# A change to a kernel

A Trainium2 kernel in raw Bass. Each change is traced through the code before it is run; then its result is given, and at the end why.

## The inputs

From the reference program:

~~~python
D_MODEL = 1024
BATCH = 1
SEQ = 512
DEPTH = 1
HEAD_DIM = 64
D_MIX = D_MODEL
D_MOBA = D_MIX // 2
D_RET = D_MIX - D_MOBA
N_HEADS_MOBA = D_MOBA // HEAD_DIM
N_HEADS_RET = D_RET // HEAD_DIM
N_PROJ = 3 * D_MOBA + 4 * D_RET
MOBA_BLOCK = 256
MOBA_TOPK = 3
Q_BLOCK = 128
RET_CHUNK = 256
REL_BUCKETS = 32
REL_MAX_DIST = 128
ROPE_BASE = 10000.0
D_FF = ((8 * D_MODEL // 3 + 255) // 256) * 256
CONV_WIDTH = 3
EPS = 1e-6
NEG = -1e30
kernel_name = 'hybrid_moba_retention_block'
_drawn_inputs = setup_inputs
def setup_inputs(seed: int = 0) -> dict:
    key = jax.random.key(seed)
    ks = jax.random.split(key, 12)
    L = DEPTH
    def nrm(k, shape, scale):
        return jax.random.normal(k, shape, jnp.float32) * scale
    return {
        'x': nrm(ks[0], (BATCH, SEQ, D_MODEL), 1.0),
        'norm_mix_pre': 1.0 + nrm(ks[1], (L, D_MODEL), 0.05),
        'w_in': nrm(ks[2], (L, D_MODEL, N_PROJ), D_MODEL ** -0.5),
        'rel_bias': nrm(ks[3], (REL_BUCKETS, N_HEADS_MOBA), 0.5),
        'w_out': nrm(ks[4], (L, D_MIX, D_MODEL), D_MIX ** -0.5),
        'norm_mix_post': 1.0 + nrm(ks[5], (L, D_MODEL), 0.05),
        'norm_ffn_pre': 1.0 + nrm(ks[6], (L, D_MODEL), 0.05),
        'w_up': nrm(ks[7], (L, D_MODEL, 2 * D_FF), D_MODEL ** -0.5),
        'conv_w': nrm(ks[8], (L, CONV_WIDTH, 2 * D_FF), CONV_WIDTH ** -0.5),
        'conv_b': nrm(ks[9], (L, 2 * D_FF), 0.02),
        'w_down': nrm(ks[10], (L, D_FF, D_MODEL), D_FF ** -0.5),
        'norm_ffn_post': 1.0 + nrm(ks[11], (L, D_MODEL), 0.05),
    }
def setup_inputs(seed=0):
    import zlib
    import numpy as np
    out = dict(_drawn_inputs(seed))
    spreads = {}
    factors = {'conv_b': 3.396}
    for name, (base, spread) in spreads.items():
        noise = np.random.default_rng([zlib.crc32(name.encode()), seed]).standard_normal(out[name].shape)
        drawn = base * np.exp(spread * noise) if base else spread * noise
        out[name] = __import__('jax').numpy.asarray(drawn.astype(out[name].dtype))
    for name, factor in factors.items():
        out[name] = (out[name] * factor).astype(out[name].dtype)
    return out
~~~

## The kernel

This version passes the check below. Parts that the changes do not touch are left out, as marked.

~~~python
import math
from contextlib import ExitStack
import concourse.bass as bass
import numpy as np
from concourse import mybir
F32 = mybir.dt.float32
F32R = mybir.dt.float32r
ALU = mybir.AluOpType
ACT = mybir.ActivationFunctionType
AX = mybir.AxisListType
P = 128
SEQ, D = 512, 1024
HD = 64
HEADS = 8
DMIX = HEADS * HD
PAIRS = HEADS // 2
DFF = 2816
FT = DFF // P
KT = D // P
ST = SEQ // P
EPS = 1e-6
# ... lines 22 to 24 left out
KA, QA, VA, KR, QR, VR, GR = range(7)
NU = 7
OUT0 = NU * PAIRS
UP0 = OUT0 + 2 * KT
DOWN0 = UP0 + 2 * FT
SWEEP = FT // 2
LAST_UNIT = DOWN0 + 2 * SWEEP
SLOTS = 4
def slot_of(n):
    if n < OUT0:
# ... lines 35 to 47 stand in the diff
    if POOL_FROM <= n < POOL_TO:
        return n + 1 - POOL_FROM
    return n + 1 if n < POOL_FROM else n + 1 - (POOL_TO - POOL_FROM)
def at_turn(f, n, i, per_turn):
    if isinstance(i, int):
        return f(n + i * per_turn)
    a, b = f(n + per_turn), f(n + 2 * per_turn)
    return (b - a) * i + (2 * a - b)
def window(dram, head, rows):
    return bass.AP(dram, head * VEC, [[1, P], [VEC, rows], [1, SEQ]])
def build(nc, x, norm_mix_pre, w_in, rel_bias, w_out, norm_mix_post, norm_ffn_pre, w_up,
          conv_w, conv_b, w_down, norm_ffn_post, rotary, decay, onehot, out):
    ctx = ExitStack()
    with ctx:
        def sb(name, shape, dt=F32):
            return ctx.enter_context(nc.sbuf_tensor(name, shape, dt))
        def sem(name):
            return ctx.enter_context(nc.semaphore(name))
        xs = sb("xs", [P, ST, D])
# ... lines 67 to 71 left out
        ident = sb("ident", [P, P])
# ... lines 73 to 81 left out
        neghalf = sb("neghalf", [P, 8])
        sumsq = sb("sumsq", [P, 16])
        meansq = sb("meansq", [P, 16])
        rstd = sb("rstd", [P, 16])
        osum = sb("osum", [P, 2 * ST, 2])
        negmax = sb("negmax", [P, HEADS])
        rowsum = sb("rowsum", [P, HEADS])
        rowinv = sb("rowinv", [P, HEADS])
        gsum = sb("gsum", [P, HEADS])
        gneg = sb("gneg", [P, HEADS])
        gvar = sb("gvar", [P, HEADS])
        gms = sb("gms", [P, HEADS])
        grstd = sb("grstd", [P, HEADS])
        work = sb("work", [P, 11776])
        def part(at, n):
            return work[:, at:at + n]
# ... lines 98 to 103 stand in the diff
        gate = part(4608, 512)
        rotc, rots = part(5120, 512), part(5632, 512)
        retp = part(6144, 2560).rearrange("p (h c) -> p h c", h=2)
        centered, squares = part(8704, 512), part(9216, 512)
        gated = squares
# ... lines 109 to 115 left out
        junk = part(4096, 1024)
        ojunk = part(6144, 512)
# ... lines 118 to 120 left out
        djunk = part(FT * SEQ, 512)
# ... lines 122 to 124 left out
        bank = [ctx.enter_context(nc.psum_tensor(f"bank{b}", [P, 512], F32)) for b in range(8)]
        UNIT_BANK = [0, 1, 0, 1, 0, 1, 7]
        S_BANK, T_BANK, YA_BANK, YR_BANK = (2, 3), (4, 5), 6, 7
        O_BANK = [(0, 1), (5, 6), (2, 3), (4, 7)]
        H_BANK = [(2, 3), (4, 5), (6, 7), (2, 3)] + O_BANK
        UP_BANK = [0, 1, 5, 6]
        DOWN_BANK = [(2, 3, 4, 7), (0, 1, 5, 6)]
        x_loaded = [sem(f"x_loaded{s}") for s in range(ST)]
        raw_loaded = [sem(f"raw_loaded{s}") for s in range(SLOTS)]
# ... lines 134 to 148 left out
        sq_done, ms_done, rstd_done = sem("sq_done"), sem("ms_done"), sem("rstd_done")
        h_rows, h_turned = sem("h_rows"), sem("h_turned")
        h_hi, h_lo = sem("h_hi"), sem("h_lo")
        w_hi, w_lo, w_lo_pool, unit_done = sem("w_hi"), sem("w_lo"), sem("w_lo_pool"), sem("unit_done")
        def lo_sem(n):
            return w_lo_pool if POOL_FROM <= n < POOL_TO else w_lo
        evacuated = sem("evacuated")
        swapped, cos_done, sin_done, rotated = sem("swapped"), sem("cos_done"), sem("sin_done"), sem("rotated")
        gate_tanh, gate_sigmoid, gate_ready = sem("gate_tanh"), sem("gate_sigmoid"), sem("gate_ready")
        aq_double, rq_double = sem("aq_double"), sem("rq_double")
# ... lines 159 to 165 stand in the diff
        r_sum, r_neg, r_centered, r_sq = sem("r_sum"), sem("r_neg"), sem("r_centered"), sem("r_sq")
        r_var, r_ms, r_rstd, r_normed = sem("r_var"), sem("r_ms"), sem("r_rstd"), sem("r_normed")
        r_turned, r_gated, r_yhi, r_ylo = sem("r_turned"), sem("r_gated"), sem("r_yhi"), sem("r_ylo")
        o_rows, o_gained = sem("o_rows"), sem("o_gained")
        o_sq, o_sum, o_ms, o_rstd = sem("o_sq"), sem("o_sum"), sem("o_ms"), sem("o_rstd")
        x_added = sem("x_added")
        tap2, tap1, tap0 = sem("tap2"), sem("tap1"), sem("tap0")
        gelu_done, f_ready = sem("gelu_done"), sem("f_ready")
        f_hi, f_lo = sem("f_hi"), sem("f_lo")
        down_rows, down_gained, down_added = sem("down_rows"), sem("down_gained"), sem("down_added")
# ... lines 176 to 179 left out
        w_down_v = w_down[0].rearrange("(k p) n -> p k n", p=P)
        bias_dram = nc.dram_tensor("bias_vectors", (HEADS, VEC), F32, kind="Internal")
        def width(t):
            return P * (t + 1)
# ... lines 184 to 188 left out
        def _(sp):
            def load_x(s):
                sp.dma_start(xs[:, s, :], x[0, s * P:(s + 1) * P, :]).then_inc(x_loaded[s], 16)
            def load(n, i, per_turn, source, k_major=True):
                c = slot_of(n)
                if not (isinstance(i, int) and freed_at(n + i * per_turn) == 0):
                    m = n if isinstance(i, int) else n + per_turn
                    last_unit = freed_at(m + (i * per_turn if isinstance(i, int) else 0)) - 1
                    sp.wait_ge(lo_sem(last_unit), at_turn(lambda k: lo_count(freed_at(k) - 1), n, i, per_turn))
                    if not isinstance(i, int):
                        sp.sem_inc(load_granted, 1)
                dst = raw[:, c, :]
                if k_major:
                    dst = dst.rearrange("p (k n) -> p k n", n=source.shape[-1])
                sp.dma_start(dst, source).then_inc(raw_loaded[c], 16)
            def load_turn(i, j0=0, j1=NU):
# ... lines 205 to 212 stand in the diff
            load_x(3)
            sp.wait_ge(const_set, 2)
            sp.dma_start(relb[0:BUCKETS, :], rel_bias).then_inc(relb_loaded, 16)
            sp.dma_start(oneh, onehot).then_inc(oneh_loaded, 16)
            sp.dma_start(convrows[:, 0:3, :], conv_w[0].rearrange("j (t p) -> t j p", p=P)).then_inc(taps_loaded, 16)
            sp.dma_start(convrows[:, 3, :], conv_b[0].rearrange("(t p) -> t p", p=P)).then_inc(cbias_loaded, 16)
            load_turn(0, 2, 4)
            sp.dma_start(rot[:], rotary).then_inc(rot_loaded, 16)
            sp.dma_start(gains[:, 1, :], norm_mix_post[0].partition_broadcast(P)).then_inc(gains1_loaded, 16)
# ... lines 222 to 224 left out
            for n in range(2 * KT):
                load(OUT0 + n, 0, 0, w_out_v[:, n % KT, :], k_major=False)
            with sp.Fori(0, SWEEP) as i:
                for j in range(4):
                    side, half = j % 2, j // 2
                    load(UP0 + j, i, 4, w_up_v[:, :, bass.ds(side * DFF + half * P + i * (2 * P), P)])
# ... lines 231 to 237 stand in the diff
            for s in range(ST):
                for half in range(2):
                    sp.wait_ge(down_added, 2 * s + half + 1)
                    sp.dma_start(out[0, s * P:(s + 1) * P, half * 512:half * 512 + 512],
                                 finished(s, half)).then_inc(out_stored, 16)
            sp.wait_ge(out_stored, 16 * 2 * ST)
        @block.gpsimd
        def _(pool):
            pool.memset(neghalf[:], -0.5).then_inc(const_set, 1)
# ... lines 247 to 249 left out
            pool.memset(ident[:], 0.0).then_inc(ident_set, 1)
            pool.wait_ge(ident_set, 1)
            pool.affine_select(out=ident[:], in_=ident[:], compare_op=ALU.not_equal, fill=1.0, base=0,
# ... lines 253 to 269 stand in the diff
                pool.wait_ge(w_hi, n + 1)
                nc.gpsimd.tensor_tensor(ws[:, c, 1, :], raw[:, c, :], ws[:, c, 0, :].bitcast(F32),
                                        ALU.subtract).then_inc(w_lo_pool, 1)
            def x_rstd(s):
                pool.wait_ge(sq_done, s + 1)
                row_rstd(s, sumsq[:, s:s + 1])
            x_rstd(0)
            x_rstd(1)
            split_lo(0)
# ... lines 279 to 292 stand in the diff
            def double_keys(keys, hi, signal, i, last_lo):
                pool.wait_ge(hi, 2 * i + 1)
                pool.wait_ge(w_lo_pool, lo_count(last_lo))
                for h in range(2):
                    own, other = slice(HD * h, HD * h + HD), slice(HD * (1 - h), HD * (1 - h) + HD)
                    nc.gpsimd.tensor_copy(keys[other, h, :], keys[own, h, :]).then_inc(signal, 1)
                    pool.wait_ge(signal, 2 * i + h + 1)
            for i in range(PAIRS):
# ... lines 301 to 307 stand in the diff
                if i:
                    pool.wait_ge(r_decayed, 8 * i)
                pool.dma_start(dtab, window(decay.tensor, 2 * i, 2)).then_inc(dtab_loaded, 16)
                split_lo(NU * i + 5)
# ... lines 312 to 333 left out
        def _(pe):
# ... lines 335 to 337 left out
            def turn_rows(t):
                banks = H_BANK[t]
                pe.wait_ge(h_rows, t + 1)
                for half in range(2):
                    if t == 3:
                        pe.wait_ge(h_lo, 2)
                    for k in range(4):
                        c = (4 * half + k) * P
                        ins = nc.tensor.transpose(bank[banks[half]][:, k * P:(k + 1) * P],
                                                  hrow[:, t % 2, c:c + P], ident[:])
                    ins.then_inc(h_turned, 1)
            def column_unit(n, dst, m0, m1, part=slice(0, SEQ), finish=True):
                c = slot_of(n)
                for m in range(m0, m1):
                    k, p = divmod(m, 3)
                    cols = slice(k * P, (k + 1) * P)
                    ins = three(dst[:, part], ws[:, c, 0, cols], ws[:, c, 1, cols], hT[:, 0, k, part], hT[:, 1, k, part],
                                p, m == 0, m == 23)
                if m1 == 24 and finish:
                    ins.then_inc(unit_done, 1)
# ... lines 358 to 360 left out
            FRONT, BACK = slice(0, SEQ // 2), slice(SEQ // 2, SEQ)
# ... lines 362 to 409 left out
            def ret_turn_out(k):
                pe.wait_ge(r_normed, 1 * k + 1)
                for t in range(ST):
                    ins = nc.tensor.transpose(bank[YR_BANK][:, t * P:(t + 1) * P],
                                              centered[:, t * P:(t + 1) * P], ident[:])
                ins.then_inc(r_turned, 1)
            def moba_values(i, first):
# ... lines 417 to 420 left out
                for t in range(ST):
                    ins = nc.tensor.transpose(bank[T_BANK[1]][:, t * P:(t + 1) * P], vA[:, t * P:(t + 1) * P], ident[:])
                ins.then_inc(vA_turned, 1)
            def moba_scores(i, u, first):
                h, qt = u // 4, u % 4
# ... lines 426 to 432 left out
                rows = slice(HD * h, HD * h + HD)
                dst, tile, wide = bank[S_BANK[u % 2]][:, 0:width(qt)], slice(qt * P, (qt + 1) * P), slice(SEQ - width(qt), SEQ)
                nc.tensor.matmul(dst, qsA[:, h, tile], ksA[:, h, wide], start=True, stop=False)
# ... lines 436 to 442 stand in the diff
                    pe.wait_ge(a_probsT, 8 * i + u - 1)
                for t in range(qt + 1):
# ... lines 445 to 459 stand in the diff
                    project(i, r // 3, 8 * (r % 3), 8 * (r % 3) + 8)
                    if not first:
# ... lines 462 to 467 left out
                for u in range(12):
# ... lines 469 to 476 left out
                        moba_mix(i, u - 3, first)
                    if u < 8:
# ... lines 479 to 484 stand in the diff
            warm(4)
            turn_rows(1)
            pe.wait_ge(h_lo, 4)
            pe.wait_ge(w_lo_pool, 1)
            column_unit(0, bank[0], 0, 24, FRONT, False)
            turn_rows(2)
# ... lines 491 to 495 left out
            for j in range(4):
                ins = nc.tensor.transpose(bank[4][:, j * 2 * FT:(j + 1) * 2 * FT], convrows[:, j, :],
                                          ident[0:2 * FT, 0:2 * FT])
            ins.then_inc(conv_turned, 1)
# ... lines 500 to 503 left out
            for b, lo, hi in ((5, 0, 512), (6, 512, VEC)):
                ins = nc.tensor.matmul(bank[b][0:HEADS, 0:hi - lo], relb[:], oneh[:, lo:hi], start=True, stop=True)
# ... lines 506 to 512 left out
            def out_rows(pass_, m0, m1):
                for m in range(m0, m1):
                    k, r = divmod(m, 12)
                    n = OUT0 + pass_ * KT + k
                    s, half, p = 2 * pass_ + r // 6, r // 3 % 2, r % 3
                    if r == 0:
                        pe.wait_ge(lo_sem(n), lo_count(n))
                        if pass_ == 0 and k < PAIRS:
                            pe.wait_ge(a_ylo, k + 1)
                        if pass_ == 0 and k >= PAIRS:
                            pe.wait_ge(r_ylo, k - PAIRS + 1)
                    rows = slice(s * P, (s + 1) * P)
                    c = slot_of(n)
                    ins = three(bank[O_BANK[s][half]][:], yT[:, 0, k, rows], yT[:, 1, k, rows],
                                ws[:, c, 0, half * 512:half * 512 + 512], ws[:, c, 1, half * 512:half * 512 + 512],
                                p, k == 0 and p == 0, k == KT - 1 and p == 2)
                    if r == 11:
                        ins.then_inc(unit_done, 1)
                    if r == 5 and k == KT - 1:
                        ins.then_inc(o_rows, 1)
# ... lines 533 to 535 left out
            for r in range(10):
                if r == 0:
                    ret_values(k)
                if r >= 2:
# ... lines 540 to 568 stand in the diff
            with pe.Fori(1, SWEEP) as i:
                for j in range(4):
                    pe.wait_ge(w_lo, 4 * i + lo_count(UP0 + j))
                    pe.wait_ge(tap0, 4 * i + (j - 3))
                    column_unit(UP0 + j, bank[UP_BANK[j]], 0, 24)
            def down_product(sweep, c, kk, s, start, stop):
                cols, rows = slice(kk * 512, kk * 512 + 512), slice(s * P, (s + 1) * P)
                for p in range(3):
                    ins = three(bank[DOWN_BANK[sweep][s]][:], yT[:, 0, 2 * c + kk, rows], yT[:, 1, 2 * c + kk, rows],
                                ws[:, c, 0, cols], ws[:, c, 1, cols], p, start and p == 0, stop and p == 2)
                return ins
            def down_unit(sweep, n0, q, i, start):
                pe.wait_ge(w_lo, 2 * i + lo_count(n0 + q))
                pe.wait_ge(f_lo, 4 * i + (2 * (n0 - DOWN0 + q) + 2))
                for kk in range(2):
                    for s in range(ST):
                        ins = down_product(sweep, slot_of(n0 + q), kk, s, start and kk == 0, False)
                ins.then_inc(unit_done, 1)
            for sweep in range(2):
                first = DOWN0 + sweep * SWEEP
# ... lines 589 to 595 stand in the diff
                    for q in range(2):
# ... lines 597 to 620 stand in the diff
            def h_evacuate(t):
                banks = H_BANK[t]
                s = t % ST
                for half in range(2):
                    act.wait_ge(h_turned, 2 * t + half + 1)
                    nc.scalar.activation(hT[:, 0, 4 * half:4 * half + 4, s * P:(s + 1) * P],
                                         bank[banks[half]][:].rearrange("p (k c) -> p k c", k=4),
                                         ACT.Copy).then_inc(h_hi, 1)
# ... lines 629 to 648 stand in the diff
            for b, lo, hi in ((5, 0, 512), (6, 512, VEC)):
                nc.scalar.activation(bvec[:, lo:hi], bank[b][0:HEADS, 0:hi - lo], ACT.Copy, scale=8.0).then_inc(bvec_ready, 1)
            def stack_hi(src, keys, queries, side, signal):
                for h in range(2):
                    own = slice(HD * h, HD * h + HD)
                    if side == 0:
                        ins = nc.scalar.activation(keys[own, h, ::-1], src[own, :], ACT.Copy)
                    else:
                        ins = nc.scalar.activation(queries[own, h, :], src[own, :], ACT.Copy)
                ins.then_inc(signal, 1)
            def evacuate(i, j, dst, first):
                act.wait_ge(unit_done, at_turn(lambda n: n + 1, j, i, NU))
                nc.scalar.activation(dst, bank[UNIT_BANK[j]][:], ACT.Copy).then_inc(evacuated, 1)
            def swap_halves(i, j, first):
                act.wait_ge(unit_done, at_turn(lambda n: n + 1, j, i, NU))
                if j == QR or not first:
                    act.wait_ge(rotated, 2 * i + (j - KR))
                for b in range(4):
                    src = 32 * (b ^ 1)
                    ins = nc.scalar.activation(rots[32 * b:32 * b + 32, :], bank[UNIT_BANK[j]][src:src + 32, :], ACT.Copy)
# ... lines 669 to 672 left out
            def moba_stack(i, side, first):
                act.wait_ge(unit_done, at_turn(lambda n: n + 1, KA + side, i, NU))
# ... lines 675 to 677 left out
            def ret_stack(i, side, first):
                act.wait_ge(rotated, 2 * i + side + 1)
# ... lines 680 to 682 left out
            def mixer_turn(i, first):
                for r in range(9):
# ... lines 685 to 689 left out
                    if r == 3:
# ... lines 691 to 697 stand in the diff
                        evacuate(i, VA, vA[:, ::-1], first)
                    if u == 1:
                        if not first:
                            act.wait_ge(a_pv, 8 * i)
                        act.wait_ge(vA_turned, 1 * i + 1)
                        nc.scalar.activation(vArow, bank[T_BANK[1]][:].rearrange("p (t c) -> p t c", t=ST),
                                             ACT.Copy).then_inc(vA_ready, 1)
                    if 2 <= u < 10:
                        v = u - 2
                        w = width(v % 4)
                        act.wait_ge(a_turned, 8 * i + v + 1)
                        if v >= 2:
                            act.wait_ge(a_pv, 8 * i + v - 1)
# ... lines 711 to 723 stand in the diff
                        swap_halves(i, QR, first)
# ... lines 725 to 733 left out
                    if u == 9:
# ... lines 735 to 741 stand in the diff
            mixer_turn(0, True)
            with act.Fori(1, PAIRS) as i:
# ... lines 744 to 747 left out
            nc.scalar.activation(vRrow, bank[T_BANK[0]][:].rearrange("p (t c) -> p t c", t=ST), ACT.Copy).then_inc(vR_ready, 1)
# ... lines 749 to 755 stand in the diff
            split_hi(OUT0 + 9)
            def out_squares(s):
# ... lines 758 to 764 stand in the diff
                row_squares(ST + s)
            for k in range(KT):
                split_hi(OUT0 + KT + k + 2)
                if k == 0:
                    act.wait_ge(o_rows, 1)
                    out_squares(0)
                    act.wait_ge(unit_done, OUT0 + KT)
# ... lines 772 to 774 left out
                if k == 3:
                    x_squares(1)
                if k == 5:
                    h_evacuate(ST)
                if k == 7:
                    h_evacuate(ST + 1)
            act.wait_ge(o_rows, 2)
            out_squares(2)
# ... lines 783 to 791 stand in the diff
                t = 2 * i + ((FT if j % 2 else 0) + j // 2)
                dst = (cb if j % 2 else ca)[:, j // 2, :]
                act.wait_ge(unit_done, 4 * i + (UP0 + j + 1))
                if not first:
                    act.wait_ge(f_ready, 2 * i + (j // 2 - 1))
                def col(tap):
                    c = 2 * FT * tap + t
                    return conv[:, c:c + 1] if isinstance(c, int) else conv[:, bass.ds(c, 1)]
                nc.scalar.activation(dst, bank[UP_BANK[j]][:], ACT.Identity, scale=col(2), bias=col(3)).then_inc(tap2, 1)
                if j % 2:
                    act.wait_ge(tap0, 4 * i + j)
                    nc.scalar.activation(ca[:, j // 2, :], ca[:, j // 2, :], ACT.Gelu_apprx_tanh).then_inc(gelu_done, 1)
            def f_split_hi(n0, q, i):
                for kk in range(2):
                    k0 = 2 * ((n0 - DOWN0) % SWEEP + q) + kk
                    k = 4 * i + k0
                    src = fT[:, k, :] if isinstance(k, int) else fT[:, bass.ds(k, 1), :].rearrange("p o c -> p (o c)")
                    nc.scalar.activation(yT[:, 0, 2 * slot_of(n0 + q) + kk, :], src, ACT.Copy).then_inc(f_hi, 1)
            def down_squares(sweep):
# ... lines 811 to 822 stand in the diff
                if j >= 2:
                    split_hi(UP0 + 2 + j)
                up_post(0, j, True)
            with act.Fori(1, SWEEP - 1) as i:
                for j in range(4):
                    split_hi(UP0 + 2 + j, i, 4)
# ... lines 829 to 849 left out
        def _(dve):
            def f32(ap):
                return ap.bitcast(F32)
            def split_lo(n, i=0, per_turn=0):
                c = slot_of(n)
                dve.wait_ge(w_hi, at_turn(lambda m: m + 1, n, i, per_turn))
                nc.vector.tensor_tensor(ws[:, c, 1, :], raw[:, c, :], f32(ws[:, c, 0, :]), ALU.subtract).then_inc(w_lo, 1)
            def normed_rows(t):
                dve.wait_ge(rstd_done, t + 1)
                if t >= 2:
                    dve.wait_ge(h_turned, 2 * (t - 1))
                nc.vector.scalar_tensor_tensor(hrow[:, t % 2, :], xs[:, t % ST, :], rstd[:, t:t + 1],
                                               gains[:, 0, :], ALU.mult, ALU.mult).then_inc(h_rows, 1)
# ... lines 863 to 909 left out
            def grouped(ap):
                return ap.rearrange("p (g e) -> p g e", e=HD)
            def spread(ap):
                return ap.unsqueeze(2).to_broadcast([P, HEADS, HD])
# ... lines 914 to 921 left out
            def ret_variance(k):
                dve.wait_ge(r_sq, 1 * k + 1)
                nc.vector.tensor_reduce(gvar[:], grouped(squares), AX.X, ALU.add).then_inc(r_var, 1)
# ... lines 925 to 928 left out
            def ret_gate(k):
                dve.wait_ge(r_turned, 1 * k + 1)
                nc.vector.tensor_tensor(gated, bank[YR_BANK][:], gate, ALU.mult).then_inc(r_gated, 1)
# ... lines 932 to 938 left out
            def bias_and_max(i, u, first):
# ... lines 940 to 943 left out
                if u >= 3:
                    dve.wait_ge(a_turned, 8 * i + u - 2)
                if not first:
                    dve.sem_inc(bias_granted, 1)
# ... lines 948 to 960 stand in the diff
                nc.vector.tensor_tensor(rotc, bank[UNIT_BANK[j]][:], rot[:, 0, :], ALU.mult).then_inc(cos_done, 1)
                nc.vector.tensor_tensor(rots, rots, rot[:, 1, :], ALU.mult).then_inc(sin_done, 1)
            def mixer_turn(i, first):
                for r in range(9):
# ... lines 965 to 969 left out
                        moba_stack(i, 0)
# ... lines 971 to 978 stand in the diff
                        if u == 1:
                            ret_center(i - 1)
                        if u == 3:
                            ret_variance(i - 1)
# ... lines 983 to 985 left out
                            ret_gate(i - 1)
                        if u == 7:
                            ret_low(i - 1)
                    if u == 4:
                        rotate(i, KR)
                    if u == 6:
                        ret_stack(i, 0)
                    if u == 7:
# ... lines 994 to 999 stand in the diff
            with dve.Fori(1, PAIRS) as i:
# ... lines 1001 to 1003 left out
            for r in range(8):
                ret_decay(k, r)
                if r in (1, 3, 5, 6):
# ... lines 1007 to 1014 stand in the diff
            ret_low(k)
            split_lo(OUT0 + 9)
            def out_gain(s):
# ... lines 1018 to 1021 left out
                for half in range(2):
                    dve.wait_ge(o_sq, 2 * s + half + 1)
                    nc.vector.tensor_tensor(orow[:, s % 2, half * 512:half * 512 + 512], bank[O_BANK[s][half]][:],
                                            gains[:, 1, half * 512:half * 512 + 512], ALU.mult).then_inc(o_gained, 1)
            def out_residual(s):
                dve.wait_ge(o_rstd, s + 1)
                dve.wait_ge(o_gained, 2 * s + 2)
                for half in range(2):
                    cols = slice(half * 512, half * 512 + 512)
                    nc.vector.scalar_tensor_tensor(xs[:, s, cols], orow[:, s % 2, cols], rstd[:, 8 + s:9 + s],
                                                   xs[:, s, cols], ALU.mult, ALU.add).then_inc(x_added, 1)
            dve.wait_ge(gains2_loaded, 16)
            for k in range(KT):
# ... lines 1035 to 1043 left out
                if k == 4:
                    normed_rows(ST + 1)
# ... lines 1046 to 1049 left out
            out_gain(2)
            out_residual(2)
# ... lines 1052 to 1059 stand in the diff
            def up_post(i, j):
                t = 2 * i + ((FT if j % 2 else 0) + j // 2)
                c = (cb if j % 2 else ca)[:, j // 2, :]
                def col(tap):
                    a = 2 * FT * tap + t
                    return conv[:, a:a + 1] if isinstance(a, int) else conv[:, bass.ds(a, 1)]
                dve.wait_ge(tap2, 4 * i + (j + 1))
                nc.vector.scalar_tensor_tensor(c[:, 1:SEQ], bank[UP_BANK[j]][:, 0:SEQ - 1], col(1), c[:, 1:SEQ],
                                               ALU.mult, ALU.add).then_inc(tap1, 1)
                dve.wait_ge(tap1, 4 * i + (j + 1))
                nc.vector.scalar_tensor_tensor(c[:, 2:SEQ], bank[UP_BANK[j]][:, 0:SEQ - 2], col(0), c[:, 2:SEQ],
                                               ALU.mult, ALU.add).then_inc(tap0, 1)
# ... lines 1072 to 1078 left out
            def down_gain(half, s):
                dve.wait_ge(down_rows, ST * half + s + 1)
                if half == 0:
                    dve.wait_ge(o_sq, 2 * ST + s + 1)
                else:
                    dve.wait_ge(o_sq, 3 * ST + s + 1)
                nc.vector.tensor_tensor(finished(s, half), bank[DOWN_BANK[half][s]][:],
                                        gains[:, 1, half * 512:half * 512 + 512], ALU.mult).then_inc(down_gained, 1)
# ... lines 1087 to 1110 left out
            for sweep in range(2):
# ... lines 1112 to 1121 left out
                down_lo(first + SWEEP - 1, 0, 0)
            def down_residual(s):
                dve.wait_ge(o_rstd, ST + s + 1)
                dve.wait_ge(down_gained, ST + s + 1)
                for half in range(2):
# ... lines 1127 to 1136 stand in the diff
    ang = (np.arange(SEQ, dtype=np.float32)[None, :] * inv.astype(np.float32)[:, None]).astype(np.float64)
    cos = np.tile(np.cos(ang), (4, 1))
# ... lines 1139 to 1170 left out
~~~

## The check

Each version is built for the chip and then run in the instruction-level simulator with its race detector on. The run must end, and the outputs must be finite and agree with the reference within bounds. A version can fail by a data race, a semaphore race, a deadlock, NaN or inf, wrong values, a read of memory that it has not written, or a refusal by the build. The simulator fills memory that was never written with NaN and refuses most reads of bytes that still belong to an earlier tile. The race detector takes semaphore waits and drains, with what follows from them, as order. Queue order serves between TensorE's matmuls and transposes, except in the row-tile case below; on another engine it does not order a compute instruction's write after an earlier compute instruction's read, whatever the distance. It also counts as data races, when nothing orders them, two engines on one PSUM bank and 32-partition quadrant, reads included; two matmuls from different row tiles of one tiling mode into one bank and quadrant; and two Pool instructions in which different Q7 cores both read or both write the same 16 partitions, the cores being counted from each operand's start partition. A wait on an engine's compute instruction covers its earlier compute instructions. Most reads of SBUF or PSUM bytes last written under another tensor's name are refused, padding included.

## Change 1, to the kernel above

~~~diff
--- before.py
+++ after.py
@@ -35,13 +35,11 @@
         return n % NU % SLOTS
     if n < DOWN0:
         return (n - OUT0) % SLOTS
-    k = (n - DOWN0) % SWEEP
-    return 2 if k == SWEEP - 1 else k % 2
+    sweep, k = divmod(n - DOWN0, SWEEP)
+    return 2 if k == SWEEP - 1 else (0, 1, 3, 0)[2 * sweep + k % 2]
 def loads_of_slot(n):
     return sum(slot_of(m) == slot_of(n) for m in range(n + 1))
 def freed_at(n):
-    if n >= DOWN0 and (n - DOWN0) % SWEEP < SWEEP - 1:
-        return n - 1
     return max((m + 1 for m in range(n) if slot_of(m) == slot_of(n)), default=0)
 POOL_FROM, POOL_TO = 0, OUT0 + 2
 def lo_count(n):
@@ -98,6 +96,7 @@
         vA = part(0, 512)
         vArow = part(512, 512).rearrange("p (t c) -> p t c", t=ST)
         probs = part(1024, 1536).rearrange("p (r c) -> p r c", r=3)
+        attended = probs[:, 2, :]
         probsT = part(2560, 1024).rearrange("p (r c) -> p r c", r=2)
         vR = part(3584, 512)
         vRrow = part(4096, 512).rearrange("p (t c) -> p t c", t=ST)
@@ -159,7 +158,8 @@
         aq_hi, aq_lo, rq_hi, rq_lo = sem("aq_hi"), sem("aq_lo"), sem("rq_hi"), sem("rq_lo")
         vA_turned, vA_ready = sem("vA_turned"), sem("vA_ready")
         a_scores, a_biased, a_exp, a_inv = sem("a_scores"), sem("a_biased"), sem("a_exp"), sem("a_inv")
-        a_probs, a_turned, a_probsT, a_pv = sem("a_probs"), sem("a_turned"), sem("a_probsT"), sem("a_pv")
+        a_turned, a_probsT, a_pv = sem("a_turned"), sem("a_probsT"), sem("a_pv")
+        a_normed, a_out_turned = sem("a_normed"), sem("a_out_turned")
         a_yhi, a_ylo = sem("a_yhi"), sem("a_ylo")
         vR_turned, vR_ready = sem("vR_turned"), sem("vR_ready")
         r_scores, r_decayed, r_pv = sem("r_scores"), sem("r_decayed"), sem("r_pv")
@@ -205,8 +205,8 @@
                 for j in range(j0, j1):
                     load(j, i, NU, w_in_v[:, :, bass.ds(GROUPS[j] * DMIX + i * P, P)])
             load_x(0)
+            load_x(1)
             sp.dma_start(gains[:, 0, :], norm_mix_pre[0].partition_broadcast(P)).then_inc(gains_loaded, 16)
-            load_x(1)
             load_turn(0, 0, 1)
             load_x(2)
             load_turn(0, 1, 2)
@@ -231,7 +231,9 @@
             for sweep in range(2):
                 cols = slice(sweep * 512, sweep * 512 + 512)
                 first = DOWN0 + sweep * SWEEP
-                with sp.Fori(0, SWEEP // 2) as i:
+                for q in range(2):
+                    load(first + q, 0, 2, w_down_v[:, 2 * q:2 * q + 2, cols])
+                with sp.Fori(1, SWEEP // 2) as i:
                     for q in range(2):
                         load(first + q, i, 2, w_down_v[:, bass.ds(2 * q + 4 * i, 2), cols])
                 load(first + SWEEP - 1, 0, 0, w_down_v[:, FT - 2:FT, cols])
@@ -253,17 +255,13 @@
                                pattern=[[-1, P]], channel_multiplier=1).then_inc(ident_set, 1)
             pool.wait_ge(ident_set, 2)
             def row_rstd(t, src):
-                nc.gpsimd.tensor_scalar(meansq[:, t:t + 1], src, 1.0 / D, EPS, ALU.mult, ALU.add).then_inc(ms_done, 1)
-                pool.wait_ge(ms_done, t + 1)
-                nc.gpsimd.tensor_tensor(rstd[:, t:t + 1], meansq[:, t:t + 1], neghalf[:, 0:1], ALU.pow).then_inc(rstd_done, 1)
+                nc.gpsimd.tensor_scalar(rstd[:, t:t + 1], src, EPS, -0.5, ALU.add, ALU.pow).then_inc(rstd_done, 1)
             def out_rstd(t):
                 pool.wait_ge(o_sq, 2 * t + 2 if t < ST else 2 * ST + ST + (t - ST) + 1)
-                nc.gpsimd.tensor_tensor(meansq[:, 8 + t:9 + t], osum[:, t, 0:1], osum[:, t, 1:2], ALU.add).then_inc(o_sum, 1)
-                pool.wait_ge(o_sum, t + 1)
-                nc.gpsimd.tensor_scalar(sumsq[:, 8 + t:9 + t], meansq[:, 8 + t:9 + t], 1.0 / D, EPS,
-                                        ALU.mult, ALU.add).then_inc(o_ms, 1)
+                nc.gpsimd.tensor_scalar(meansq[:, 8 + t:9 + t], osum[:, t, 0:1], osum[:, t, 1:2], EPS,
+                                        ALU.add, ALU.add).then_inc(o_ms, 1)
                 pool.wait_ge(o_ms, t + 1)
-                nc.gpsimd.tensor_tensor(rstd[:, 8 + t:9 + t], sumsq[:, 8 + t:9 + t], neghalf[:, 0:1],
+                nc.gpsimd.tensor_tensor(rstd[:, 8 + t:9 + t], meansq[:, 8 + t:9 + t], neghalf[:, 0:1],
                                         ALU.pow).then_inc(o_rstd, 1)
             def split_lo(n):
                 c = slot_of(n)
@@ -279,14 +277,13 @@
             x_rstd(2)
             split_lo(1)
             x_rstd(3)
+            split_lo(2)
             pool.wait_ge(bvec_ready, 2)
             pool.dma_start(bias_dram[:, :], bvec[:]).then_inc(bvec_stored, 16)
             pool.wait_ge(bvec_stored, 16)
             def group_rstd(k):
                 pool.wait_ge(r_var, k + 1)
-                nc.gpsimd.tensor_scalar(gms[:], gvar[:], 1.0 / HD, EPS, ALU.mult, ALU.add).then_inc(r_ms, 1)
-                pool.wait_ge(r_ms, k + 1)
-                nc.gpsimd.tensor_tensor(grstd[:], gms[:], neghalf[:], ALU.pow).then_inc(r_rstd, 1)
+                nc.gpsimd.tensor_scalar(grstd[:], gvar[:], EPS, -0.5, ALU.add, ALU.pow).then_inc(r_rstd, 1)
             def rotary_sum(i, side):
                 pool.wait_ge(sin_done, 2 * i + side + 1)
                 nc.gpsimd.tensor_tensor(rotc, rotc, rots, ALU.add).then_inc(rotated, 1)
@@ -301,7 +298,8 @@
                 if i:
                     pool.wait_ge(a_biased, 8 * i)
                 pool.dma_start(btab, window(bias_dram, 2 * i, 2)).then_inc(btab_loaded, 16)
-                split_lo(NU * i + 2)
+                if i:
+                    split_lo(NU * i + 2)
                 split_lo(NU * i + 3)
                 double_keys(ksA, aq_hi, aq_double, i, NU * i + 3)
                 split_lo(NU * i + 4)
@@ -436,7 +434,7 @@
                 nc.tensor.matmul(dst, qsA[rows, h, tile], klA[rows, wide], start=False, stop=True).then_inc(a_scores, 1)
             def moba_turn(i, u):
                 qt = u % 4
-                pe.wait_ge(a_probs, 8 * i + u + 1)
+                pe.wait_ge(a_exp, 8 * i + u + 1)
                 if u < 2:
                     pe.wait_ge(vA_ready, 1 * i + 1)
                 else:
@@ -445,15 +443,20 @@
                     ins = nc.tensor.transpose(bank[T_BANK[u % 2]][:, t * P:(t + 1) * P],
                                               probs[:, u % 3, t * P:(t + 1) * P], ident[:])
                 ins.then_inc(a_turned, 1)
+            def moba_turn_out(i):
+                pe.wait_ge(a_normed, 1 * i + 1)
+                for t in range(ST):
+                    ins = nc.tensor.transpose(bank[YA_BANK][:, t * P:(t + 1) * P], attended[:, t * P:(t + 1) * P], ident[:])
+                ins.then_inc(a_out_turned, 1)
             def moba_mix(i, u, first):
                 h, qt = u // 4, u % 4
                 if u == 0 and not first:
                     pe.wait_ge(a_ylo, 1 * i)
                 pe.wait_ge(a_probsT, 8 * i + u + 1)
                 for t in range(qt + 1):
-                    ins = nc.tensor.matmul(bank[YA_BANK][HD * h:HD * h + HD, qt * P:(qt + 1) * P],
-                                           vArow[:, 3 - qt + t, HD * h:HD * h + HD],
-                                           probsT[:, u % 2, t * P:(t + 1) * P], start=t == 0, stop=t == qt)
+                    ins = nc.tensor.matmul(bank[YA_BANK][:, (2 * qt + h) * HD:(2 * qt + h + 1) * HD],
+                                           probsT[:, u % 2, t * P:(t + 1) * P],
+                                           vArow[:, 3 - qt + t, HD * h:HD * h + HD], start=t == 0, stop=t == qt)
                 ins.then_inc(a_pv, 1)
             def mixer_turn(i, first):
                 for r in range(6 if first else 0, 9):
@@ -479,6 +482,7 @@
                         moba_scores(i, u, first)
                     if 2 <= u < 10:
                         moba_turn(i, u - 2)
+                moba_turn_out(i)
             pe.wait_ge(ident_set, 2)
             warm(12)
             turn_rows(0)
@@ -540,29 +544,33 @@
                     ret_mix(k, r - 2)
                 if r < 8:
                     ret_scores(k, r)
-                if r == 0:
+                if r == 1:
                     pe.wait_ge(a_ylo, PAIRS)
                 out_rows(0, 5 * r, 5 * r + 5)
-            out_rows(0, 50, 84)
+            out_rows(0, 50, 77)
             ret_turn_out(k)
-            out_rows(0, 84, 96)
+            out_rows(0, 77, 96)
             pe.wait_ge(r_gated, PAIRS)
             pe.wait_ge(r_decayed, 8 * PAIRS)
             pe.wait_ge(vR_ready, PAIRS)
-            for k in range(KT):
+            for k in range(KT - 2):
                 out_rows(1, 12 * k, 12 * k + 12)
                 if k == 4:
                     turn_rows(ST)
-                if k == 6:
-                    turn_rows(ST + 1)
+            a, b = 12 * (KT - 2), 12 * (KT - 1)
+            out_rows(1, a, a + 6)
+            turn_rows(ST + 1)
+            out_rows(1, b, b + 6)
+            out_rows(1, a + 6, a + 12)
+            out_rows(1, b + 6, b + 12)
             for j in range(4):
                 if j == 0:
                     pe.wait_ge(h_lo, 2 * ST + 4)
-                if j == 3:
-                    turn_rows(ST + 2)
                 pe.wait_ge(w_lo, lo_count(UP0 + j))
-                column_unit(UP0 + j, bank[UP_BANK[j]], 0, 24, FRONT, False)
-            turn_rows(ST + 3)
+                column_unit(UP0 + j, bank[UP_BANK[j]], 0, 12, FRONT)
+                if j >= 2:
+                    turn_rows(ST + j)
+                column_unit(UP0 + j, bank[UP_BANK[j]], 12, 24, FRONT, False)
             pe.wait_ge(h_lo, 4 * ST)
             for j in range(4):
                 column_unit(UP0 + j, bank[UP_BANK[j]], 0, 24, BACK)
@@ -589,7 +597,7 @@
                 if sweep == 0:
                     pe.wait_ge(h_lo, 4 * ST)
                 else:
-                    pe.wait_ge(tap0, 2 * 2 * FT // 2)
+                    pe.wait_ge(tap0, 2 * FT)
                 for q in range(2):
                     down_unit(sweep, first, q, 0, q == 0)
                 with pe.Fori(1, SWEEP // 2 - 1) as i:
@@ -597,24 +605,23 @@
                         down_unit(sweep, first, q, i, False)
                 down_unit(sweep, first, 0, SWEEP // 2 - 1, False)
                 n = first + SWEEP - 1
-                pe.wait_ge(w_lo, lo_count(n))
-                pe.wait_ge(f_lo, 2 * (n - DOWN0) + 2)
-                for s in range(ST):
+                for m, s in ((n - 1, 0), (n - 1, 1), (n, 0), (n, 1), (n - 1, 2), (n, 2), (n - 1, 3), (n, 3)):
+                    if s == 0:
+                        pe.wait_ge(w_lo, lo_count(m))
+                        pe.wait_ge(f_lo, 2 * (m - DOWN0) + 2)
                     for kk in range(2):
-                        ins = down_product(sweep, slot_of(n - 1), kk, s, False, False)
-                    if s == ST - 1:
+                        ins = down_product(sweep, slot_of(m), kk, s, False, m == n and kk == 1)
+                    if m == n:
+                        ins.then_inc(down_rows, 1)
+                    elif s == ST - 1:
                         ins.then_inc(unit_done, 1)
-                    for kk in range(2):
-                        ins = down_product(sweep, slot_of(n), kk, s, False, kk == 1)
-                    ins.then_inc(down_rows, 1)
                 pe.wait_ge(down_rows, ST * sweep + ST)
                 pe.sem_inc(unit_done, 1)
         @block.scalar
         def _(act):
             def split_hi(n, i=0, per_turn=0):
                 c = slot_of(n)
-                act.wait_ge(raw_loaded[c], at_turn(lambda m: 16 * loads_of_slot(m), n, i, per_turn)
-                            if n < DOWN0 else 16 * (i * 1) + 16 * loads_of_slot(n))
+                act.wait_ge(raw_loaded[c], at_turn(lambda m: 16 * loads_of_slot(m), n, i, per_turn))
                 if not (isinstance(i, int) and freed_at(n + i * per_turn) == 0):
                     act.wait_ge(unit_done, at_turn(freed_at, n, i, per_turn))
                 nc.scalar.activation(ws[:, c, 0, :], raw[:, c, :], ACT.Copy).then_inc(w_hi, 1)
@@ -629,20 +636,21 @@
             def row_squares(t):
                 if t:
                     act.wait_ge(sq_done, t)
-                nc.scalar.activation(junk, xs[:, t % ST, :], ACT.Square, accum_out=sumsq[:, t:t + 1]).then_inc(sq_done, 1)
+                nc.scalar.activation(junk, xs[:, t % ST, :], ACT.Square, scale=D ** -0.5, accum_out=sumsq[:, t:t + 1]).then_inc(sq_done, 1)
             def x_in(s):
                 act.wait_ge(x_loaded[s], 16)
                 row_squares(s)
             x_in(0)
             x_in(1)
+            split_hi(0)
             h_evacuate(0)
-            split_hi(0)
+            h_evacuate(1)
             x_in(2)
-            h_evacuate(1)
             split_hi(1)
             x_in(3)
             h_evacuate(2)
             h_evacuate(3)
+            split_hi(2)
             act.wait_ge(conv_turned, 1)
             nc.scalar.activation(conv[:], bank[4][:, 0:8 * FT], ACT.Copy).then_inc(conv_ready, 1)
             act.wait_ge(bvec_made, 1)
@@ -691,7 +699,7 @@
                         moba_stack(i, 0, first)
                     if r == 6:
                         moba_stack(i, 1, first)
-                    if r % 3 == 1:
+                    if r % 3 == 1 and not (r == 1 and first):
                         split_hi(r // 3 + 2, i, NU)
                 for u in range(12):
                     if u == 0:
@@ -711,13 +719,14 @@
                         nc.scalar.activation(probsT[:, v % 2, 0:w], bank[T_BANK[v % 2]][:, 0:w],
                                              ACT.Copy).then_inc(a_probsT, 1)
                     if u < 8:
-                        w = width(u % 4)
+                        w, g = width(u % 4), 2 * (u % 4) + u // 4
                         act.wait_ge(a_biased, 8 * i + u + 1)
                         nc.scalar.activation(probs[:, u % 3, 0:w], probs[:, u % 3, 0:w], ACT.Exp, scale=-1.0,
-                                             bias=negmax[:, u:u + 1], accum_out=rowsum[:, u:u + 1]).then_inc(a_exp, 1)
+                                             bias=negmax[:, u:u + 1],
+                                             accum_out=rowsum[:, g:g + 1]).then_inc(a_exp, 1)
                     if u == 2 and not first:
                         act.wait_ge(r_centered, 1 * i)
-                        nc.scalar.activation(squares, centered, ACT.Square).then_inc(r_sq, 1)
+                        nc.scalar.activation(squares, centered, ACT.Square, scale=HD ** -0.5).then_inc(r_sq, 1)
                     if u == 3:
                         swap_halves(i, KR, first)
                     if u == 6:
@@ -735,7 +744,7 @@
                         ret_stack(i, 1, first)
                     if u % 3 == 1:
                         split_hi(u // 3 + 5, i, NU)
-                act.wait_ge(a_pv, 8 * i + 8)
+                act.wait_ge(a_out_turned, 1 * i + 1)
                 nc.scalar.activation(yT[:, 0, i, :] if isinstance(i, int)
                                      else yT[:, 0, bass.ds(i, 1), :].rearrange("p o c -> p (o c)"),
                                      bank[YA_BANK][:], ACT.Copy).then_inc(a_yhi, 1)
@@ -749,7 +758,7 @@
             for n in range(2, 8):
                 split_hi(OUT0 + n)
             act.wait_ge(r_centered, PAIRS)
-            nc.scalar.activation(squares, centered, ACT.Square).then_inc(r_sq, 1)
+            nc.scalar.activation(squares, centered, ACT.Square, scale=HD ** -0.5).then_inc(r_sq, 1)
             split_hi(OUT0 + 8)
             act.wait_ge(r_gated, PAIRS)
             nc.scalar.activation(yT[:, 0, KT - 1, :], gated, ACT.Copy).then_inc(r_yhi, 1)
@@ -758,7 +767,7 @@
                 for half in range(2):
                     if s or half:
                         act.wait_ge(o_sq, 2 * s + half)
-                    nc.scalar.activation(ojunk, bank[O_BANK[s][half]][:], ACT.Square,
+                    nc.scalar.activation(ojunk, bank[O_BANK[s][half]][:], ACT.Square, scale=D ** -0.5,
                                          accum_out=osum[:, s, half:half + 1]).then_inc(o_sq, 1)
             def x_squares(s):
                 act.wait_ge(x_added, 2 * s + 2)
@@ -783,9 +792,9 @@
             split_hi(UP0 + 2)
             act.wait_ge(unit_done, UP0)
             out_squares(3)
+            x_squares(2)
             split_hi(UP0 + 3)
-            for s in (2, 3):
-                x_squares(s)
+            x_squares(3)
             for s in (2, 3):
                 h_evacuate(ST + s)
             def up_post(i, j, first):
@@ -811,12 +820,12 @@
                 for s in range(ST):
                     act.wait_ge(down_rows, ST * sweep + s + 1)
                     act.wait_ge(o_sq, 2 * ST + ST * sweep + s)
-                    nc.scalar.activation(djunk, bank[DOWN_BANK[sweep][s]][:], ACT.Square,
+                    nc.scalar.activation(djunk, bank[DOWN_BANK[sweep][s]][:], ACT.Square, scale=D ** -0.5,
                                          accum_out=osum[:, ST + s, sweep:sweep + 1]).then_inc(o_sq, 1)
             def down_hi(n0, q, i):
                 c = slot_of(n0 + q)
                 act.wait_ge(raw_loaded[c], 16 * i + 16 * loads_of_slot(n0 + q))
-                act.wait_ge(unit_done, 2 * i + freed_at(n0 + q))
+                act.wait_ge(unit_done, at_turn(freed_at, n0 + q, i, 2))
                 nc.scalar.activation(ws[:, c, 0, :], raw[:, c, :], ACT.Copy).then_inc(w_hi, 1)
                 f_split_hi(n0, q, i)
             for j in range(4):
@@ -948,13 +957,13 @@
                 nc.vector.tensor_tensor_reduce(out=probs[:, u % 3, 0:w], in0=bank[S_BANK[u % 2]][:, 0:w],
                                                in1=btab[:, h, 0:w], scale=-0.125, scalar=3.0e38, op0=ALU.add,
                                                op1=ALU.min, accum_out=negmax[:, u:u + 1]).then_inc(a_biased, 1)
-            def normalise(i, u):
-                w = width(u % 4)
-                dve.wait_ge(a_exp, 8 * i + u + 1)
-                nc.vector.reciprocal(rowinv[:, u:u + 1], rowsum[:, u:u + 1]).then_inc(a_inv, 1)
-                dve.wait_ge(a_inv, 8 * i + u + 1)
-                nc.vector.tensor_scalar(probs[:, u % 3, 0:w], probs[:, u % 3, 0:w], rowinv[:, u:u + 1], None,
-                                        ALU.mult).then_inc(a_probs, 1)
+            def normalise(i):
+                dve.wait_ge(a_exp, 8 * i + 8)
+                nc.vector.reciprocal(rowinv[:], rowsum[:]).then_inc(a_inv, 1)
+                dve.wait_ge(a_inv, 1 * i + 1)
+                dve.wait_ge(a_pv, 8 * i + 8)
+                nc.vector.tensor_tensor(grouped(attended), grouped(bank[YA_BANK][:]), spread(rowinv[:]),
+                                        ALU.mult).then_inc(a_normed, 1)
             def rotate(i, j):
                 side = j - KR
                 dve.wait_ge(swapped, 2 * i + side + 1)
@@ -971,8 +980,6 @@
                     if r == 6:
                         moba_stack(i, 1)
                 for u in range(12):
-                    if 1 <= u < 9:
-                        normalise(i, u - 1)
                     if u < 8:
                         bias_and_max(i, u, first)
                     if not first:
@@ -994,6 +1001,7 @@
                         rotate(i, QR)
                     if u == 9:
                         ret_stack(i, 1)
+                normalise(i)
                 dve.wait_ge(a_yhi, 1 * i + 1)
                 nc.vector.tensor_tensor(y_slice(1, i), bank[YA_BANK][:], f32(y_slice(0, i)), ALU.subtract).then_inc(a_ylo, 1)
             mixer_turn(0, True)
@@ -1007,8 +1015,8 @@
                     split_lo(OUT0 + 2 + (1, 3, 5, 6).index(r))
             split_lo(OUT0 + 6)
             ret_center(k)
+            ret_variance(k)
             split_lo(OUT0 + 7)
-            ret_variance(k)
             ret_norm(k)
             split_lo(OUT0 + 8)
             ret_gate(k)
@@ -1052,8 +1060,8 @@
             split_lo(UP0 + 2)
             out_gain(3)
             out_residual(3)
+            normed_rows(ST + 2)
             split_lo(UP0 + 3)
-            normed_rows(ST + 2)
             normed_rows(ST + 3)
             h_low(ST + 2)
             h_low(ST + 3)
@@ -1127,10 +1135,8 @@
                     nc.vector.scalar_tensor_tensor(finished(s, half), finished(s, half), rstd[:, 12 + s:13 + s],
                                                    xs[:, s, half * 512:half * 512 + 512],
                                                    ALU.mult, ALU.add).then_inc(down_added, 1)
-            down_gain(1, 0)
             for s in range(ST):
-                if s + 1 < ST:
-                    down_gain(1, s + 1)
+                down_gain(1, s)
                 down_residual(s)
 def rotary_table():
     inv = np.float32(10000.0) ** (-np.arange(0, HD, 2, dtype=np.float32) / np.float32(HD))
~~~

### Trace

1. Hunks in order.
- `slot_of`/`freed_at`: down units take slots (0,1) in sweep 0, (3,0) in sweep 1, 2 for the last; the special `freed_at` goes.
- `attended = probs[:, 2, :]`; new semaphores `a_normed`, `a_out_turned`; `a_probs` goes.
- SP: `load_x(1)` earlier; the first down pair of each sweep is peeled.
- Pool: `row_rstd`, `out_rstd`, `group_rstd` shortened; `split_lo(2)` hoisted.
- PE: `moba_turn` waits on `a_exp`; `moba_turn_out` added; `moba_mix` swaps operands in bank 6; out, up and down tails reordered.
- ACT: Square scales, `rowsum` column `g`, hoisted splits, yT copy after `a_out_turned`, `x_squares(2)` earlier, `down_hi` wait.
- DVE: `normalise` once per turn; `ret_variance`, `normed_rows`, `down_gain` moved.

2. Slots by number. DOWN0 = 28+16+44 = 88. Sweep 0: 88→0, 89→1, 90→0, ..., 97→1, 98→2. Sweep 1: 99→3, 100→0, ..., 107→3, 108→0, 109→2. The last up units 84..87 hold slots 0..3. So `freed_at`: 88→85, 89→86, 90→89, 98→87, 99→88, 100→97, 101→100, 102→101, 109→99.

3. Does `at_turn` stay linear? For n=88 with symbolic i it uses f(90)=89 and f(92)=91, giving 2i+87; i=1 gives 89, i=4 gives 95 for unit 96. For n=99: 2i+98; for n=100: 2i+99. The SP peel handles i=0 with integers, since 85 and 97 break the line. If the unprinted ACT loop runs i=0 symbolically, it waits for 87, 98 or 99, all reached. In `down_hi`, `16 * i + 16 * loads_of_slot(n0 + q)` needs one load per slot per turn, which holds in both sweeps.

4. Does slot 3 put yT out of range or overwrite live data? `2 * slot_of(n0 + q) + kk` gives 6, 7 of eight chunks; their last readers are `out_rows`, long before `unit_done` 88. Unit 100 writes chunks 0, 1 after 97, that is after unit 96 has been consumed. PE reads with `2 * c + kk`, the same slot. The DVE low half is in left-out lines.

5. Down tail: order (97,0),(97,1),(98,0),(98,1),(97,2),(98,2),(97,3),(98,3). Waits on `w_lo` and `f_lo` stand at s == 0 for each m, so each unit is guarded before its first read. `unit_done` is 97 before the tail, 98 at (97,3), 99 by `sem_inc` after `down_rows` 4. Unit 98's high half asks only for 87, so no cycle. Each s has its own bank, with `start` set only on k=0; no bits are cleared mid-group.

6. `moba_mix` shapes: lhsT = probsT [128 keys, 128 queries], rhs = vArow [128, 64], output [128 queries, 64] at columns (2qt+h)*64. h=0,qt=0 is 0..63; h=1,qt=3 is 448..511. Each group runs to its end before the next `start`; the Trainium skill's PSUM page says `first_mm` clears bits, not data, so finished columns survive. After normalising, tile t holds head 0 then head 1, and its transpose puts h*64+e on partitions and t*128+q on columns, which is the old layout of bank 6.

7. Normalising: `g = 2 * (u % 4) + u // 4` matches the column group, and `spread(rowinv[:])` is [128, 8, 64]. All eight `rowsum` columns are written before `a_exp` 8i+8. The values are exp(s - max) at most 1, and deferring the division is exact algebra. There is one PSUM input, and the output is SBUF, legal on VectorE.

8. Does `attended` collide with probs row 2? Its last probs use is u=5; `a_pv` 8i+8 follows all PE turns, so the transposes of u=5 have finished. PE reads it after `a_normed`; the next DVE write to the row (u=2 of the next turn) follows DVE's wait on `a_yhi` i+1, which ACT gives only after `a_out_turned`. Within a turn, `bias_and_max` waits `a_turned` u-2 for the row three back, covering the exp too. The same chain covers `rowsum` and `negmax`.

9. Bank 6: DVE reads, `a_normed`, PE transposes, `a_out_turned`, ACT reads, `a_yhi`, DVE reads, `a_ylo`, next `moba_mix` waits `a_ylo`. Every hop has a wait. A cycle? DVE's `normalise` needs mix 7, which PE issues at u=10; PE waits for `a_normed` only after its loop. None.

10. The `a_ylo` PAIRS wait moves to r == 1. At r=0 `out_rows(0, 0, 5)` has r 0..4, so banks 0 and 1 only; banks 5 and 6 start at m=6 and m=9, after the wait at m=5. DVE's reads of banks 0 and 1 precede `normalise` in its queue, and PE has waited on `a_normed`. ACT's VR evacuation of bank 1 is a data need of `ret_values`, whose wait lines are left out. m=0 itself waits `a_ylo` 1 for yT chunk 0.

11. `ret_turn_out` at m=77 lies in k=6, before k=7 at m=84 needs `r_ylo` 4. ACT's `split_hi(OUT0 + 7)` needs `unit_done` OUT0+4, met at m=47, so `r_sq` is reachable; `ret_variance` then precedes `split_lo(OUT0 + 7)`, which PE needs only at m=84. Closed.

12. Pass 1 tail: 72..77, turn, 84..89, 78..83, 90..95. `wait lo` stands at r==0 of each k; `unit_done` comes for k=6 then k=7; `o_rows` comes at m=89, when s=2 is complete. Unit OUT0+15 reuses OUT0+11's slot, already done. `turn_rows(ST+1)` needs `normed_rows` at DVE k==4.

13. Up units: transposes into (2,3) and (4,7) fall between halves of groups in banks 5 and 6; no bank is shared. `turn_rows(6)` needs DVE `normed_rows(6)`, now before `split_lo(UP0 + 3)`, and ACT's `x_squares(2)`, now before `split_hi(UP0 + 3)`. `turn_rows(7)` follows that lo wait, and nothing it needs waits for PE work behind it.

14. Scales: Square with `D ** -0.5` gives means for all uses of `sumsq` and `osum`; `HD ** -0.5` serves both `r_sq` sites. Pool then computes (m+EPS)^-0.5, and (a+b+EPS) with a wait on `o_ms` before pow. Pow already ran on Pool as tensor_tensor; the Trainium skill does not say whether its immediate form is refused.

15. Start: ACT runs split 0, evacuate 0, 1, `x_in(2)`. `h_evacuate(1)` needs rows 0 and 1 and Pool's `x_rstd(1)`, but nothing of `x_in(2)`. `split_hi(2)` waits on an SP load that itself waits just for `const_set`. Pool's `if i:` and ACT's `not (r == 1 and first)` remove exactly one split each, keeping counts. The final `down_gain(1, s)` lifts `down_gained` to ST+s+1 before its residual.

16. Forecast: no failure follows from the printed lines. The riskiest new access is `normalise` writing `attended` over probs row 2, closed by `dve.wait_ge(a_pv, 8 * i + 8)` and, for the next turn, by `a_yhi` behind `a_out_turned`. The remaining doubt is the left-out down loops and the Pool immediate pow.

Verdict before the run: it passes the check (chance of passing: 77 in 100).

### Result

The version was refused by the build.

~~~text
AssertionError: tensor_scalar on nc.gpsimd: op0=add and op1=pow must each be one of bypass, add, subtract, mult, max, min, is_equal, is_gt, is_ge, is_le, is_lt, the Pool engine's TENSOR_SCALAR op set (neuron-cc: NCC_IXCG966 "Instruction engine check failed (Pool)"; a bit-vector op pair is a Vector-engine-only form there, NCC_IBIR766). not_equal and the bit-vector ops run on nc.vector.tensor_scalar; divide, pow, mod and abs_max on neither engine's tensor_scalar
  line 246, in build: @block.gpsimd
  line 274, in _: x_rstd(0)
  line 273, in x_rstd: row_rstd(s, sumsq[:, s:s + 1])
  line 258, in row_rstd: nc.gpsimd.tensor_scalar(rstd[:, t:t + 1], src, EPS, -0.5, ALU.add, ALU.pow).then_inc(rstd_done, 1)
~~~

## Trying a fix

The build refuses `op0=add and op1=pow` in a `nc.gpsimd.tensor_scalar`: `pow` is outside the Pool engine's TENSOR_SCALAR set, and the message excludes it from VectorE's form as well. The trace shows `row_rstd(s, sumsq[:, s:s + 1])` at the first call, `x_rstd(0)`. The change brought this in by folding `-0.5` into the addition as an immediate; step 14 left that form open. `group_rstd` has the same pair and would be refused next. This repair keeps the new scaling by ACT, adds EPS once, and raises to the power through `tensor_tensor` with `neghalf`, the form that already built. Between the two Pool instructions it needs a wait, because the second reads what the first wrote. `out_rstd` uses only add with add and already takes its power that way, so it stays.

~~~diff
--- before.py
+++ after.py
@@ -256,5 +256,7 @@
             pool.wait_ge(ident_set, 2)
             def row_rstd(t, src):
-                nc.gpsimd.tensor_scalar(rstd[:, t:t + 1], src, EPS, -0.5, ALU.add, ALU.pow).then_inc(rstd_done, 1)
+                nc.gpsimd.tensor_scalar(meansq[:, t:t + 1], src, 1.0, EPS, ALU.mult, ALU.add).then_inc(ms_done, 1)
+                pool.wait_ge(ms_done, t + 1)
+                nc.gpsimd.tensor_tensor(rstd[:, t:t + 1], meansq[:, t:t + 1], neghalf[:, 0:1], ALU.pow).then_inc(rstd_done, 1)
             def out_rstd(t):
                 pool.wait_ge(o_sq, 2 * t + 2 if t < ST else 2 * ST + ST + (t - ST) + 1)
@@ -284,5 +286,7 @@
             def group_rstd(k):
                 pool.wait_ge(r_var, k + 1)
-                nc.gpsimd.tensor_scalar(grstd[:], gvar[:], EPS, -0.5, ALU.add, ALU.pow).then_inc(r_rstd, 1)
+                nc.gpsimd.tensor_scalar(gms[:], gvar[:], 1.0, EPS, ALU.mult, ALU.add).then_inc(r_ms, 1)
+                pool.wait_ge(r_ms, k + 1)
+                nc.gpsimd.tensor_tensor(grstd[:], gms[:], neghalf[:], ALU.pow).then_inc(r_rstd, 1)
             def rotary_sum(i, side):
                 pool.wait_ge(sin_done, 2 * i + side + 1)
~~~

Both forms and both waits stood in the passing kernel; only the factors `1.0 / D` and `1.0 / HD` become `1.0`, since ACT's Square now scales. `ms_done`, `r_ms`, `meansq` and `gms` are still declared, and the counts `t + 1` and `k + 1` are unchanged. The patch adds no tile. What remains is a second fault hidden by the early refusal, most likely in the left-out down loops or the peeled loads, which no longer increment `load_granted`. Chance of passing: 74 in 100.

The patched version failed with a data race.

~~~text
RaceCondition: Single-core race (core 0)
WRITE(work) without proper synchronization with prior op READ(work) which is DVE instruction #33, but this WRITE is only synchronized with DVE instructions through #32.
Prior Instruction I-3237 : DVE TensorTensor wait:S[rq_hi]>=1 out=[dt.float32r@klR_set+511:[[512, 64], [-1, 512]]] in=[dt.float32@work_set+5120:[[11776, 64], [1, 512]], dt.float32@ksR_set+511:[[1024, 64], [-1, 512]]] op=AluOpType.subtract 
Current Instruction I-3243 : DVE TensorTensor wait:S[swapped]>=2 out=[dt.float32@work_set+5120:[[11776, 128], [1, 512]]] in=[dt.float32@bank0_set:[[512, 128], [1, 512]], dt.float32@rot_set:[[1024, 128], [1, 512]]] op=AluOpType.mult  update:S[cos_done]++1
~~~

### A second try, on top of the first

The Pool refusal is gone and was rightly explained; a race that it hid now shows. The read is in DVE's `ret_stack(i, 0)` at u=6: I-3237 takes `rotc`, `work` at 5120, for `klR`. The write is `rotate(i, QR)` at u=7, I-3243, again into `rotc`. Its wait, `swapped` at 2, orders nothing after that read, and DVE's queue does not order a write after an earlier read. Before the change, `normalise(i, 6)` stood between them and waited on `a_inv` from a later DVE instruction. Deferring `normalise` removed that cover. The repair can be a wait on a DVE instruction issued after the read. `bias_and_max(i, 7)` is one and signals `a_biased` 8i+8. The KR rotation of the next turn still follows an `a_inv` wait, so one place suffices.

~~~diff
--- before.py
+++ after.py
@@ -1003,4 +1003,5 @@
                         ret_stack(i, 0)
                     if u == 7:
+                        dve.wait_ge(a_biased, 8 * i + 8)
                         rotate(i, QR)
                     if u == 9:
~~~

`bias_and_max(i, 7)` is issued before the new wait and after `ret_stack(i, 0)`, so `a_biased` reaches 8i+8 without anything behind the wait, and no cycle arises. That wait covers the earlier read. No count changes. Another order that the per-row `normalise` used to give may be missing in left-out lines, and the down loops with their peeled loads have not yet been reached by a run. Chance of passing: 71 in 100.

The patched version passed the check.

The run confirms that both edits together meet the check, and the patched version was not run on a chip. The patch cures both faults. It gives up folding pow into `tensor_scalar` in `row_rstd` and `group_rstd`, and DVE now waits for `bias_and_max(i, 7)` before it starts the second rotation. The second cause takes the read as `ret_stack`'s, whose body is left out; the `rq_hi` wait and `klR` make that likely.

## Why change 1 failed

The first rule is that of the instruction: an op accepted in Pool's `tensor_tensor` is not thereby accepted in its `tensor_scalar`. The message gives the op set of Pool's `tensor_scalar`, which lacks pow, and the passing kernel used pow in Pool's `tensor_tensor`. Before the change both sites used mult and add in `tensor_scalar` and left pow to `tensor_tensor` with `neghalf`.

The second rule is stated under the check: on an engine other than TensorE, queue order does not order a compute instruction's write after an earlier compute instruction's read. `rotc` is one buffer for both rotations, so such a pair occurs in each turn. What protected it was a wait inside the per-row `normalise`, put there so that the multiplication could read `rowinv`. That wait covered the engine's earlier instructions too. When the work moved behind the loop, the wait went with it.

The patch takes its order from the completion of `bias_and_max`, a DVE instruction already issued between the two.

On a chip. The build refuses this version, so no program exists and nothing reaches a chip.

The trace in hindsight. Step 14 reached the right instruction, saw that pow had run on Pool only as `tensor_tensor`, and left the immediate form open. Step 16 kept that doubt and still forecast a pass. It ranked the write to `attended` as the riskiest access, and neither fault lay there. Step 14 also did not name `group_rstd` as a second place. Its scales were right.

The code before the change offered a hint. The tile `neghalf`, filled with -0.5, fed pow through `tensor_tensor`, although the `tensor_scalar` beside it takes immediates. The first op pair was full in any case, so this was a reason to look and no proof.

The second fault was missed outright. Steps 7 to 9 checked what the deferred `normalise` itself reads and writes, but no step asked what its removed waits had ordered for the other DVE instructions in the loop. The printed lines show `rotate(i, KR)` at u == 4, `ret_stack(i, 0)` at u == 6 and `rotate(i, QR)` at u == 7, with the wait on `a_inv` gone from between the last two. Apart from both faults, step 3 leaves one value out of its list: for unit 89 a symbolic i=0 gives 88, which is reached as well.

To carry over. When a change folds an op into another instruction of the same engine, check that op against that instruction's own op set: on Pool, pow in `tensor_tensor` does not license pow in `tensor_scalar`. When a change moves a wait out of a loop, look for every pair of accesses that the wait also ordered, on that engine or, through its later signals, on another, above all a buffer that is read and then written again.
